# A change to a kernel

A Trainium2 kernel in Tile. Each change is traced through the code before it is run; then its result is given, and at the end why.

## The inputs

From the reference program:

~~~python
D_MODEL = 1024
BATCH = 1
SEQ = 256
DEPTH = 2
GRID_W = 64
CTX_LEN = 256
N_BRANCH = 4
BRANCH_W = 512
GDN_HEADS = 4
GDN_DK = 128
GDN_DV = 128
GDN_CHUNK = 64
SHORT_CONV = 5
CONF_KW = 31
CONF_GROUPS = 4
FFT_GROUPS = 4
SGU_CHUNK = 128
SGU_GROUPS = 4
MOE_GROUPS = 4
MOE_PER_GROUP = 4
N_EXPERTS = MOE_GROUPS * MOE_PER_GROUP
MOE_TOPK = 2
EXPERT_HIDDEN = 512
DN_ALPHA = (2 * DEPTH) ** 0.25
DN_BETA = (8 * DEPTH) ** -0.25
LN_EPS = 1e-6
OFF_Q = 0
OFF_K = OFF_Q + GDN_HEADS * GDN_DK
OFF_V = OFF_K + GDN_HEADS * GDN_DK
OFF_Z = OFF_V + GDN_HEADS * GDN_DV
OFF_A = OFF_Z + GDN_HEADS * GDN_DV
OFF_B = OFF_A + 2 * GDN_HEADS
OFF_CONF = OFF_B + 2 * GDN_HEADS
OFF_FFT = OFF_CONF + 2 * BRANCH_W
OFF_SGU = OFF_FFT + BRANCH_W
OFF_GATE = OFF_SGU + 2 * BRANCH_W
N_IN = OFF_GATE + N_BRANCH * D_MODEL
kernel_name = 'hybrid_gdn_conformer_fnet_sgu_hmoe'
~~~

The reference program's inputs, by name, type and shape:

~~~text
x: float32 [1, 256, 1024]
c: float32 [1, 1024]
ctx: float32 [1, 256, 1024]
c_ctx: float32 [1024]
w_mod: float32 [2, 1024, 6144]
b_mod: float32 [2, 6144]
w_in: float32 [2, 1024, 8720]
b_in: float32 [2, 8720]
gdn_conv_w: float32 [2, 5, 1536]
gdn_a_log: float32 [2, 2, 4]
gdn_dt_bias: float32 [2, 2, 4]
gdn_norm_w: float32 [2, 128]
conf_dw_w: float32 [2, 31, 512]
conf_dw_b: float32 [2, 512]
conf_ln_g: float32 [2, 512]
conf_ln_b: float32 [2, 512]
sgu_ln_g: float32 [2, 512]
sgu_ln_b: float32 [2, 512]
sgu_ws: float32 [2, 4, 128, 128]
sgu_bs: float32 [2, 4, 128]
w_branch: float32 [2, 4, 512, 1024]
w_out: float32 [2, 1024, 1024]
b_out: float32 [2, 1024]
ln1_g: float32 [2, 1024]
ln1_b: float32 [2, 1024]
ln2_g: float32 [2, 1024]
ln2_b: float32 [2, 1024]
router_group_w: float32 [2, 1024, 4]
router_group_b: float32 [2, 4]
router_expert_w: float32 [2, 1024, 16]
router_expert_b: float32 [2, 16]
expert_w_gate: float32 [2, 16, 1024, 512]
expert_w_up: float32 [2, 16, 1024, 512]
expert_w_down: float32 [2, 16, 512, 1024]
~~~

## The kernel

This version passes the check below. Parts that the changes do not touch are left out, as marked.

~~~python
import math
from contextlib import ExitStack
import numpy as np
import concourse.bass as bass
import concourse.tile as tile
from concourse import mybir
F32 = mybir.dt.float32
F32R = mybir.dt.float32r
BF16 = mybir.dt.bfloat16
I32 = mybir.dt.int32
AF = mybir.ActivationFunctionType
ALU = mybir.AluOpType
AX = mybir.AxisListType
P = 128
D = 1024
KD = 8
NL = 2
NE = 16
EH = 512
SEQ = 256
EPS = 1e-6
ALPHA = (2 * NL) ** 0.25
PAIRS = ((0, 3), (1, 2))
STEPS = ((0, 0), (1, 0), (1, 1), (0, 1))
# ... lines 25 to 31 stand in the diff
    for n, w in spec:
        r[n] = (o, w)
        o += w
# ... lines 35 to 42 left out
CONSTF = (("ccsc", 256), ("ct", 512), ("st", 512))
# ... lines 44 to 46 left out
def constants():
# ... lines 48 to 50 left out
    pl = m % 64
# ... lines 52 to 75 left out
    at = 2 * np.pi * ((np.outer(t, t)) % SEQ) / SEQ
# ... lines 77 to 86 left out
def sincos():
    n, d, gw = SEQ, D, 64
    rows = n // gw
    row = np.broadcast_to(np.arange(rows, dtype=np.float32)[:, None], (rows, gw)).reshape(-1)
# ... lines 91 to 97 left out
def layout(i):
# ... lines 99 to 102 left out
    bi, wi = i["b_in"], i["w_in"]
    bcm = np.concatenate([bi[:, :O_AB], bi[:, O_CONF:]], 1).reshape(NL, 68, P).transpose(0, 2, 1)
    cw = i["gdn_conv_w"].reshape(NL, 5, 12, P).transpose(0, 3, 2, 1)
    chn = lambda a: a.reshape(NL, -1, P).transpose(0, 2, 1)
    dw = i["conf_dw_w"].reshape(NL, 31, 4, P).transpose(0, 3, 2, 1)
    bm = np.zeros((NL, P, 3, 512), np.float32)
# ... lines 109 to 111 left out
            for r in range(2):
                bm[:, 32 * g + r, b, :] = i["b_mod"][:, 512 * j:512 * (j + 1)]
    rw = np.concatenate([i["router_group_w"], i["router_expert_w"]], 2).reshape(NL, KD, P, 20).transpose(0, 2, 1, 3)
# ... lines 115 to 121 stand in the diff
                rb=np.concatenate([i["router_group_b"], i["router_expert_b"]], 1))
    f["rows"] = np.concatenate([rows[n] for n, _ in ROWS], 1)
    f["big"] = np.stack([i["ln1_g"], i["ln1_b"], i["ln2_g"], i["ln2_b"]], 1)
    f["sbs"] = i["sgu_bs"].reshape(NL, 512)
    c = constants()
    f["const"], f["constb"], f["constf"] = pack(c, CONST), pack(c, CONSTB), pack(c, CONSTF)
    wall = np.concatenate([wi[:, :, :O_AB], wi[:, :, O_CONF:]], 2)
    f["wch"] = wall.reshape(NL, KD, P, 68, P).transpose(0, 3, 2, 1, 4).reshape(NL, 68, P, D)
    f["wab"] = wi[:, :, O_AB:O_CONF].reshape(NL, KD, P, 16).transpose(0, 2, 1, 3)
    f["wbr"] = i["w_branch"].reshape(NL, 4, 4, P, 4, 2, P).transpose(0, 1, 4, 3, 5, 2, 6).reshape(NL, 4, 4, P, D)
    f["wout"] = i["w_out"].reshape(NL, KD, P, KD, P).transpose(0, 3, 2, 1, 4).reshape(NL, KD, P, D)
    f["wmod"] = i["w_mod"].reshape(NL, 4, 2, P, 12, 512).transpose(0, 4, 1, 3, 2, 5).reshape(NL, 12, 4, P, D)
# ... lines 134 to 149 stand in the diff
    def nm(self, s):
# ... lines 151 to 158 stand in the diff
        if self.dbg is not None and name in self.dbg:
            self.nc.sync.dma_start(self.dbg[name], ap)
    def c(self, n):
        o, w = CO[n]
        return self.const[:, o:o + w]
    def cb(self, n):
        o, w = CB[n]
        return self.constb[:, o:o + w]
    def pp(self, n):
        o, w = PO[n]
        return self.part[:, o:o + w]
    def rr(self, n):
        o, w = RO[n]
        return self.rowt[:, o:o + w]
# ... lines 173 to 179 stand in the diff
                self.layer(l)
    def mm(self, out, lhsT, rhs, start, stop, **k):
        self.nc.tensor.matmul(out, lhsT, rhs, start=start, stop=stop, **k)
    def tr(self, out, in_):
        self.nc.tensor.transpose(out, in_, self.c("ident")[:in_.shape[0], :in_.shape[0]])
    def tt(self, out, a, b, op=ALU.mult, eng=None):
        (eng or self.nc.vector).tensor_tensor(out, a, b, op)
    def act(self, out, in_, func=AF.Copy, **k):
        self.nc.scalar.activation(out, in_, func, **k)
# ... lines 189 to 193 left out
        cbf = self.sb([P, NCB_], "xm")
# ... lines 195 to 205 left out
        self.ones = self.sb([P, P], "ones")
# ... lines 207 to 211 left out
        self.mods = [self.tc.dram_tile([2, 6 * D], F32, name=f"mods{l}") for l in range(NL)]
        self.ys = self.tc.dram_tile([23 * P, D], F32, name="ys")
        zero = self.sb([P, D], "xm")
# ... lines 215 to 222 left out
        hi = self.sb([P, D], "wh", F32R)
        lo = self.sb([P, D], "wl", F32R)
# ... lines 225 to 227 left out
    def mm3(self, out, sh, sl, mh, ml, first, last):
        self.mm(out, sh, mh, first, False)
        self.mm(out, sh, ml, False, False)
        self.mm(out, sl, mh, False, last)
    def proj(self, l, c, nt, tag="mm"):
        hi, lo = self.split(self.wload(self.a["wch"][l, c]))
        pt = self.ps(tag)
# ... lines 235 to 238 left out
    def bias(self, i):
        o = PO["b_cm"][0] + i
        return self.part[:, o:o + 1]
    def modulation(self, l, banks):
        nc = self.nc
        if 0 in banks:
            self.modT[l] = self.sb([P, 6, KD, 2], f"modT{l}")
        mt = self.modT[l]
        for b in banks:
            rows = self.sb([P, 512], "mt")
            bm = self.sb([P, 512], "mt")
            nc.gpsimd.dma_start(bm, self.a["bmod"][l, :, b, :])
            pt = self.ps()
            for kp in range(4):
                ws = [self.wload(self.a["wmod"][l, 4 * b + g, kp]) for g in range(4)]
                for kk in range(2):
                    for g in range(4):
                        self.mm(pt[32 * g:32 * g + 32, :], self.silc[:, 2 * kp + kk, :], ws[g][:, 512 * kk:512 * kk + 512],
                                kp == 0 and kk == 0, kp == 3 and kk == 1, tile_position=(0, 32 * g), skip_group_check=True)
            self.tt(rows, pt, bm, ALU.add)
            for g in range(4):
                j = 4 * b + g
                nc.gpsimd.dma_start(self.mods[l][:, 512 * j:512 * j + 512], rows[32 * g:32 * g + 2, :])
            pt = self.ps()
            for cb in range(4):
                self.tr(pt[:, 128 * cb:128 * cb + 128], rows[:, 128 * cb:128 * cb + 128])
            v = pt.rearrange("p (c m h x) -> p c m h x", c=4, m=2, h=2)
            for m in range(2):
                for hf in range(2):
                    nc.vector.tensor_copy(mt[:, 2 * b + m, 4 * hf:4 * hf + 4, :], v[:, :, m, hf, 0:2])
            if b == 0:
                nc.vector.tensor_scalar(mt[:, 1], mt[:, 1], 1.0, None, op0=ALU.add)
    def modrow(self, l, m, r):
        t = self.sb([P, D], "mrow")
        self.nc.gpsimd.dma_start(t, self.mods[l][r, D * m:D * m + D].partition_broadcast(P))
        return t
    def norm_stats(self, src, tag):
        nc = self.nc
        st = self.sb([P, 2, 6], tag + "bst")
        ag = self.sb([P, 2], tag + "bag")
        rs = self.sb([P, 1], tag + "brs")
        nc.vector.bn_stats(st[:, 0], src[:, 0:512])
        nc.vector.bn_stats(st[:, 1], src[:, 512:1024])
        nc.vector.bn_aggr(ag, st)
        self.act(rs, ag[:, 1:2], AF.Sqrt, bias=self.eps, scale=1.0)
        nc.vector.reciprocal(rs, rs)
        return ag[:, 0:1], rs
    def norm_rows(self, dst, src, tag=""):
        mu, rs = self.norm_stats(src, tag)
        self.nc.vector.tensor_scalar(dst, src, mu, rs, op0=ALU.subtract, op1=ALU.mult)
    def load_h(self, l, tt, dst):
        nc = self.nc
        src = self.hs if l else self.a["h0"]
        nc.gpsimd.dma_start(dst, src[128 * tt:128 * tt + 128, :])
        if l == 0 and tt < 2:
            t = self.sb([P, D], "xm")
            nc.gpsimd.dma_start(t, self.a["pos"][128 * tt:128 * tt + 128, :])
            self.tt(dst, dst, t, ALU.add)
    def mod1(self, l):
        nc = self.nc
        self.xh = self.sb([P, KD, 512], "xh", F32R)
        self.xl = self.sb([P, KD, 512], "xl", F32R)
        for s in (0, 1):
            xs = []
            for u in range(2):
                xn = self.sb([P, D], "xn")
                self.load_h(l, 2 * s + u, xn)
                self.norm_rows(xn, xn, f"m{u}")
                xs.append(xn)
            for k2 in range(4):
                pt = self.ps("mm" if k2 % 2 else "g")
                for kk in range(2):
                    for u in range(2):
                        k = 2 * k2 + kk
                        self.tr(pt[:, 256 * kk + 128 * u:256 * kk + 128 * u + 128], xs[u][:, 128 * k:128 * k + 128])
                xf = self.sb([P, 512], "xf")
                for kk in range(2):
                    k = 2 * k2 + kk
                    src = pt[:, 256 * kk:256 * kk + 256]
                    hi = self.xh[:, k, 256 * s:256 * s + 256]
                    sc, sh = self.modT[l][:, 1, k, s:s + 1], self.modT[l][:, 0, k, s:s + 1]
                    self.act(hi, src, AF.Identity, bias=sh, scale=sc)
                    nc.vector.tensor_scalar(xf[:, 256 * kk:256 * kk + 256], src, sc, sh, op0=ALU.mult, op1=ALU.add)
                k = 2 * k2
                self.tt(self.xl[:, k:k + 2, 256 * s:256 * s + 256], xf.rearrange("p (k t) -> p k t", k=2),
                        self.xh[:, k:k + 2, 256 * s:256 * s + 256].bitcast(F32), ALU.subtract)
    def hilo(self, dst, src, act_src=None):
        self.act(dst[:, 0], src)
        self.tt(dst[:, 1], src, dst[:, 0].bitcast(F32), ALU.subtract)
    def qkv(self, l, last):
# ... lines 329 to 335 stand in the diff
            ntok = 256 * nseg
            for hd in range(4):
                t = 4 * grp + hd
                pt = self.proj(l, t, ntok)
                cb = self.sb([P, 2, 260], "cbuf")
                nc.gpsimd.memset(cb[:, :, 0:2], 0.0)
                nc.gpsimd.memset(cb[:, :, 258:260], 0.0)
                self.act(cb[:, 0:nseg, 2:258], pt.rearrange("p (s t) -> p s t", s=nseg), AF.Identity, bias=self.bias(t), scale=1.0)
                if grp == 2:
                    raw = self.sb([P, 512], "ca")
                else:
                    if hd % 2 == 0:
                        rt = self.sb([P, 2, 512], "raw")
                    raw = rt[:, hd % 2]
                    raws[t] = raw
                o = raw[:, :ntok].rearrange("p (s t) -> p s t", s=nseg)
                nc.vector.tensor_scalar(o, cb[:, 0:nseg, 0:256], cw[:, t, 0:1], None, op0=ALU.mult)
                for k in range(1, 5):
                    nc.vector.scalar_tensor_tensor(o, cb[:, 0:nseg, k:k + 256], cw[:, t, k:k + 1], o, op0=ALU.mult, op1=ALU.add)
                if grp == 2:
                    sv = self.sb([P, 2, 4, 64], "sv")
                    src = raw.rearrange("p (s c i) -> p s c i", s=2, c=4)
                    for a in range(2):
                        p0, p1 = PAIRS[a]
                        self.act(sv[:, :, 2 * a:2 * a + 2, :], src[:, :, p0:p1 + 1:p1 - p0, :], AF.Silu)
                    pt2 = self.ps("g")
# ... lines 362 to 368 stand in the diff
            nseg = 1 if (last and grp == 0) else 2
            ntok = 256 * nseg
            for hd in range(4):
                x = raws[4 * grp + hd][:, :ntok]
                sq = self.sb([P, 512], "sq")
                self.act(sq[:, :ntok], x, AF.Square)
                pt = self.ps("g")
                self.mm(pt[:, :ntok], self.ones, sq[:, :ntok], True, True)
                self.act(sq[:, :ntok], pt[:, :ntok], AF.Sqrt, bias=self.eps if grp else self.epsq, scale=1.0 if grp else 128.0)
                nc.vector.reciprocal(sq[:, :ntok], sq[:, :ntok])
# ... lines 379 to 384 left out
    def ab(self, l):
        nc = self.nc
        w = self.sb([P, KD * 16], "wab")
        nc.gpsimd.dma_start(w, self.a["wab"][l].rearrange("p k n -> p (k n)"))
        wr = self.sb([P, 2, KD * 16], "wabr", F32R)
        self.hilo(wr, w)
        pt = self.ps()
# ... lines 392 to 394 left out
        abT = self.sb([P, 512], "ev")
        self.act(abT[0:16, :], pt[0:16, :])
        pt = self.ps("g")
        for tt in range(4):
            self.tr(pt[:, 16 * tt:16 * tt + 16], abT[0:16, 128 * tt:128 * tt + 128])
        ab = self.sb([P, 4, 16], "ab")
# ... lines 401 to 422 left out
        self.act(b, b, AF.Exp, scale=-1.0)
# ... lines 424 to 427 left out
        for dst, src in ((self.g, g), (self.beta, b)):
# ... lines 429 to 457 left out
        self.nmix = self.sb([P, 2, 4, 4], "nmix")
# ... lines 459 to 462 left out
        for hd in range(4):
# ... lines 464 to 468 left out
    def gdn_base(self):
        nc = self.nc
        U = self.sb([P, 16, 32], "Ux")
        A16 = self.c("A16").rearrange("p (k n) -> p k n", k=2)
        mB16 = self.c("mB16").rearrange("p (k n) -> p k n", k=2)
        for tp in range(4):
            g = self.g[:, tp].rearrange("p (d h) -> p d h", d=2)
            pk = self.kkmat(tp, 1)
            K16 = self.sb([P, 4, 4, 16], "KQ")
# ... lines 478 to 483 left out
            G16 = self.sb([P, 2, 4, 16], "G16")
# ... lines 485 to 489 left out
            E16 = self.sb([P, 2, 4, 16], "E16")
# ... lines 491 to 499 left out
        Q = self.sb([P, 512], "Ux")
        nc.vector.transpose(Q, U.rearrange("p c i -> p (c i)"))
        Qv = Q.rearrange("p (c g r) -> p g c r", c=16, g=2)
        R = self.sb([P, 512], "Ux")
# ... lines 504 to 509 left out
        for i in range(1, 16):
            tmp = self.sb([P, 512], "Ux")[:, 0:2 * i * i].rearrange("p (g c j) -> p g c j", g=2, c=i)
            self.tt(tmp, Qv[:, :, 0:i, i][:, :, None, :].to_broadcast([P, 2, i, i]), Rv[:, :, 0:i, 0:i])
            nc.vector.tensor_reduce(Rv[:, :, 0:i, i], tmp, AX.X, ALU.add)
        RT = self.sb([P, 512], "Ux")
# ... lines 515 to 517 left out
        self.RU = self.sb([P, 16, 32], "RU")
        self.RTU = self.sb([P, 16, 32], "RTU")
        nc.vector.transpose(self.RU.rearrange("p c i -> p (c i)"), R)
        nc.vector.transpose(self.RTU.rearrange("p c i -> p (c i)"), RT)
    def gdn_pair(self, tp, need_o):
# ... lines 523 to 532 left out
        K0 = self.sb([P, 4, 64], "KQ")
        self.tt(K0, pk[:, :, 0, :], self.c("nodiag")[:, None, :].to_broadcast([P, 4, 64]))
        XU = self.sb([P, 512], "XU")
        if need_o:
            r["attnT"] = at = self.sb([P, 512], "attnT")
        p1 = self.ps("g")
        for k in range(nk):
            G = self.sb([P, 4, 64], "G1")
# ... lines 541 to 546 left out
            E = self.sb([P, 4, 64], "E1")
# ... lines 548 to 553 left out
        R, RT = self.sb([P, 512], "Rx"), self.sb([P, 512], "Rx")
        for dst, src in ((R, self.RU), (RT, self.RTU)):
# ... lines 556 to 565 left out
        for s in range(2):
# ... lines 567 to 569 left out
            W = self.sb([P, 512], "W")
            self.tt(W.rearrange("p (x i) -> p x i", x=8), pt.rearrange("p (x i) -> p x i", x=8), lvl[:, s, None, :].to_broadcast([P, 8, 64]))
            if s == 0:
                p1 = self.ps("g")
                blockmm(p1, lambda x: (RT, W), True)
                p2 = self.ps("g")
                blockmm(p2, lambda x: (W, RT), True)
                Rn, RTn = self.sb([P, 512], "R"), self.sb([P, 512], "RT")
                self.act(Rn, p1)
                nc.vector.tensor_copy(RTn, p2)
                R, RT = Rn, RTn
            else:
                p2 = self.ps("g")
                blockmm(p2, lambda x: (W, RT) if x < 4 else (RT, W), True)
                ZT = self.sb([P, 512], "ZT")
# ... lines 585 to 587 left out
        for hd in range(4):
            kt = self.sb([P, 2, 64], "ktmp")
            nc.gpsimd.tensor_scalar(kt, self.qk[:, hd, seg, 2 * pr:2 * pr + 2, 0, :], 1.0, None, op0=ALU.mult)
            self.tr(pk2[:, 128 * hd:128 * hd + 128], kt.rearrange("p c i -> p (c i)"))
        r["ktok"] = self.sb([P, 512], "ktok")
        self.act(r["ktok"], pk2)
        return r
    def gdn_scan(self, seg, prs, S, need_o, need_s):
        nc = self.nc
        for s in range(4):
            pr, hfF = STEPS[s]
            R = prs[pr]
            tp = 2 * seg + pr
            hf = (hfF, 1 - hfF)
# ... lines 602 to 608 stand in the diff
                    for d in range(2):
                        kT = self.qk[:, hd, seg, 2 * pr + hf[d], 0, :]
                        self.mm(pa[sls[d], 128 * hd:128 * hd + 128], kT, S[:, d, hd, :], True, True, tile_position=(0, 64 * hf[d]))
# ... lines 612 to 618 stand in the diff
                for d in range(2):
                    c = 256 * d + 64 * hd
                    self.mm(pb[sls[d], 128 * hd:128 * hd + 128], R["ZT"][sls[d], c:c + 64], t1[sls[d], 128 * hd:128 * hd + 128], True, True,
                            tile_position=(64 * hf[d], 64 * hf[d]))
            vn = self.sb([P, 512], "vn")
            self.act(vn, pb)
            if need_s or s < 3:
                vns = self.sb([P, 512], "vns")
                for hd in range(4):
                    c = slice(128 * hd, 128 * hd + 128)
                    self.act(vns[:, c], pb[:, c], AF.Copy, scale=self.emix[:, hfF, tp, hd:hd + 1])
            if need_o and not first:
# ... lines 631 to 635 left out
                tmp = self.sb([P, 512], "tmp")
# ... lines 637 to 639 left out
            if need_s or s < 3:
                if first:
                    S = self.sb([P, 2, 4, 128], "S")
                for d in range(2):
# ... lines 644 to 647 left out
                    if first:
                        nc.vector.tensor_copy(S[:, d].rearrange("p h v -> p (h v)"), pd)
                    else:
                        for hd in range(4):
                            nc.vector.scalar_tensor_tensor(S[:, d, hd, :], S[:, d, hd, :], self.egl[:, hf[d], tp, 4 * d + hd:4 * d + hd + 1],
                                                           pd[:, 128 * hd:128 * hd + 128], op0=ALU.mult, op1=ALU.add)
            if need_o:
                po = self.ps("g")
                for hd in range(4):
                    for d in range(2):
# ... lines 658 to 664 stand in the diff
                    self.tt(o, po, tmp, ALU.add)
                else:
                    o2 = self.sb([P, 512], "o2")
                    self.tt(o2, po, tmp, ALU.add)
                    self.tt(o, o, o2, ALU.add, eng=nc.gpsimd)
# ... lines 670 to 676 stand in the diff
            prs = [self.gdn_pair(2 * seg + pr, need_o) for pr in range(2)]
            S = self.gdn_scan(seg, prs, S, need_o, seg == 1)
            self.dump(f"S{l}", S)
    def rms_z(self, l, nt):
        nc = self.nc
        T = nt // 128
# ... lines 683 to 694 stand in the diff
            pt = self.proj(l, 12 + hd, nt)
            z = self.sb([P, 512], "zt")[:, :nt]
# ... lines 697 to 703 stand in the diff
            pv = p2[:, :nt].rearrange("p (s c i) -> p s c i", s=T // 2, c=4)
            for s in range(T // 2):
                for a in range(2):
                    p0, p1 = PAIRS[a]
                    sl = slice(p0, p1 + 1, p1 - p0)
                    nc.vector.scalar_tensor_tensor(xv[:, s, sl, :], pv[:, s, 2 * a:2 * a + 2, :], self.pp("norm_w"), zv[:, s, sl, :],
                                                   op0=ALU.mult, op1=ALU.mult)
            b = self.sb([P, 2, 512], "br", F32R)
            self.hilo(b[:, :, :nt], x)
            br.append(b)
        return br
# ... lines 715 to 720 stand in the diff
        nc.vector.tensor_scalar(hb, self.part[:, o0:o0 + 4], 0.5, None, op0=ALU.mult)
        br = []
        for c in range(4):
            pa = self.proj(l, 16 + c, nt)
            a = self.sb([P, 512], "ca")[:, :nt]
            self.act(a, pa, AF.Identity, bias=self.bias(16 + c), scale=1.0)
            pg = self.proj(l, 20 + c, nt)
            th = self.sb([P, 512], "cth")[:, :nt]
            self.act(th, pg, AF.Tanh, bias=hb[:, c:c + 1], scale=0.5)
            cb = self.sb([P, 2, 286], "cbuf2")
            nc.gpsimd.memset(cb[:, :, 0:15], 0.0)
            nc.gpsimd.memset(cb[:, :, 271:286], 0.0)
            s3 = lambda t: t.rearrange("p (s t) -> p s t", s=ns)
            nc.vector.scalar_tensor_tensor(cb[:, :ns, 15:271], s3(th), 1.0, s3(a), op0=ALU.add, op1=ALU.mult)
            x = self.sb([P, 512], "cacc")[:, :nt]
            nc.vector.tensor_scalar(s3(x), cb[:, :ns, 0:256], dw[:, c, 0:1], None, op0=ALU.mult)
            for k in range(1, 31):
                nc.vector.scalar_tensor_tensor(s3(x), cb[:, :ns, k:k + 256], dw[:, c, k:k + 1], s3(x), op0=ALU.mult, op1=ALU.add)
            self.act(x, x, AF.Identity, bias=self.pp("dw_b")[:, c:c + 1], scale=0.5)
            pm = self.ps()[:, :nt]
            self.mm(pm, self.ones, x, True, True)
            nc.vector.scalar_tensor_tensor(x, pm, -1.0 / 128, x, op0=ALU.mult, op1=ALU.add)
            sq = self.sb([P, 512], "sq")[:, :nt]
            self.act(sq, x, AF.Square)
            pv = self.ps()[:, :nt]
            self.mm(pv, self.ones, sq, True, True)
# ... lines 747 to 755 stand in the diff
        nc = self.nc
        cs = self.sb([P, 256], "ccsc")
        nc.gpsimd.dma_start(cs, self.a["constf"][:, 0:256])
        ctst = self.sb([P, 4, 256], "ctst")
        nc.gpsimd.dma_start(ctst.rearrange("p k t -> p (k t)"), self.a["constf"][:, 256:1280])
        ct, st = ctst[:, 0:2], ctst[:, 2:4]
        br = []
        for c in range(4):
            pt = self.proj(l, 24 + c, nt)
            x = self.sb([P, 512], "ca")[:, :nt]
            self.act(x, pt, AF.Identity, bias=self.bias(24 + c), scale=1.0)
            p2 = self.ps()
            for s in range(nt // 256):
                p1 = self.ps()
                for u in range(2):
                    t0 = 256 * s + 128 * u
                    self.mm(p1[:, 256 * u:256 * u + 256], x[:, t0:t0 + 128], cs, True, True)
                A = self.sb([P, 2, 256], "fA")
                self.act(A.rearrange("p u n -> p (u n)"), p1)
                o = p2[:, 256 * s:256 * s + 256]
                for u in range(2):
                    self.mm(o, A[:, u, 0:128], ct[:, u, :], u == 0, False)
                    self.mm(o, A[:, u, 128:256], st[:, u, :], False, u == 1)
            b = self.sb([P, 2, 512], "br", F32R)
            self.hilo(b[:, :, :nt], p2[:, :nt])
            br.append(b)
        return br
# ... lines 783 to 793 stand in the diff
        br = []
        for c in range(4):
            vln = self.sb([P, 4, 128], "vln")
            pt = self.proj(l, 32 + c, nt)
            v = self.sb([P, 512], "ca")[:, :nt]
            self.act(v, pt, AF.Gelu_apprx_tanh, bias=self.bias(32 + c), scale=1.0)
            p2 = self.ps()
            for tt in range(T):
                self.tr(p2[:, 128 * tt:128 * tt + 128], v[:, 128 * tt:128 * tt + 128])
# ... lines 803 to 814 left out
            u = self.sb([P, 512], "ca")[:, :nt]
# ... lines 816 to 819 left out
            x = self.sb([P, 512], "ev")[:, :nt]
            xv = x.rearrange("p (t q) -> p t q", t=T)
            nc.vector.scalar_tensor_tensor(xv, p1[:, :nt].rearrange("p (t q) -> p t q", t=T), self.pp("sln_g")[:, c:c + 1],
                                           sbs[:, c, None, :].to_broadcast([P, T, 128]), op0=ALU.mult, op1=ALU.add)
            self.tt(x, x, u)
            b = self.sb([P, 2, 512], "br", F32R)
# ... lines 826 to 828 left out
    def merge(self, l, i, br, nt, first):
        nc = self.nc
        for dt in range(8):
            if dt % 2 == 0:
                bh, bl = self.split(self.wload(self.a["wbr"][l, i, dt // 2]))
            pg = self.proj(l, 36 + 8 * i + dt, nt)
            th = self.sb([P, 512], "cth")[:, :nt]
            self.act(th, pg, AF.Tanh, bias=self.hbg[:, 8 * i + dt:8 * i + dt + 1], scale=0.5)
            pp = self.ps()[:, :nt]
            for k in range(4):
                s = slice(512 * (dt % 2) + 128 * k, 512 * (dt % 2) + 128 * k + 128)
                self.mm3(pp, bh[:, s], bl[:, s], br[k][:, 0, :nt], br[k][:, 1, :nt], k == 0, k == 3)
            m = self.merged[:, dt, :nt]
            if first:
                nc.vector.scalar_tensor_tensor(m, th, 1.0, pp, op0=ALU.add, op1=ALU.mult)
            else:
                t = self.sb([P, 512], "mt")[:, :nt]
# ... lines 846 to 855 stand in the diff
        ns = ntt // 2
        mh = self.sb([P, KD, 512], "xh", F32R)
        ml = self.sb([P, KD, 512], "xl", F32R)
        for k in range(KD):
            self.act(mh[:, k, :nt], self.merged[:, k, :nt])
            self.tt(ml[:, k, :nt], self.merged[:, k, :nt], mh[:, k, :nt].bitcast(F32), ALU.subtract)
        g1, b1 = self.bigrows(l, 0)
        s1 = self.sb([P, KD, 2], "ys1")
        s2 = self.sb([P, KD, 2], "ys2")
        m2 = self.modT[l][:, 2]
        nc.vector.tensor_scalar(s1, m2, 0.5, None, op0=ALU.mult)
        self.tt(s2, m2, self.pp("b_out")[:, :, None].to_broadcast([P, KD, 2]))
        yT = self.sb([P, KD, 512], "yT")
        for dt in range(KD):
            wh, wl = self.split(self.wload(self.a["wout"][l, dt]))
            pt = self.ps()[:, :nt]
            for k in range(KD):
                s = slice(128 * k, 128 * k + 128)
                self.mm3(pt, wh[:, s], wl[:, s], mh[:, k, :nt], ml[:, k, :nt], k == 0, k == KD - 1)
            for s in range(ns):
                self.act(yT[:, dt, 256 * s:256 * s + 256], pt[:, 256 * s:256 * s + 256], AF.Identity, scale=s1[:, dt, s:s + 1], bias=s2[:, dt, s:s + 1])
        rw = self.pp("rw").rearrange("p (k n) -> p k n", k=KD)
        self.h = self.sb([P, 4, D], "h")
        plog = self.ps("g")
        for tt in range(ntt):
            r = tt // 2
            if tt % 2 == 0:
                m3, m4 = self.modrow(l, 3, r), self.modrow(l, 4, r)
                nc.vector.tensor_scalar(m4, m4, 1.0, None, op0=ALU.add)
            h1 = self.h[:, tt]
            self.load_h(l, tt, h1)
            x = self.sb([P, D], "xm")
            for q in range(2):
                pt = self.ps()
                for k in range(4):
                    self.tr(pt[:, 128 * k:128 * k + 128], yT[:, 4 * q + k, 128 * tt:128 * tt + 128])
                c = slice(512 * q, 512 * q + 512)
                nc.vector.scalar_tensor_tensor(x[:, c], h1[:, c], ALPHA, pt, op0=ALU.mult, op1=ALU.add)
            xn = self.sb([P, D], "xn")
            self.norm_rows(xn, x, f"a{tt % 2}")
            self.tt(xn, xn, g1)
            self.tt(h1, xn, b1, ALU.add)
            xm = self.sb([P, D], "xm")
# ... lines 899 to 902 left out
            hT = self.sb([P, KD, P], "h2Tt")
# ... lines 904 to 912 left out
    def route(self, l, ntt):
        nc = self.nc
        T = ntt
        pt = self.plog
        lg = self.sb([P, 4, 20], "lg")
        v = nc.vector
        v.tensor_tensor(lg[:, :T], pt[:, :20 * T].rearrange("p (t n) -> p t n", t=T), self.rr("rb")[:, None, :].to_broadcast([P, T, 20]), ALU.add)
# ... lines 920 to 923 left out
        f4 = self.c("first4")[:, None, :].to_broadcast([P, T, 4])
# ... lines 925 to 939 left out
        tmp = self.sb([P, 4, 16], "rt16")[:, :T]
# ... lines 941 to 951 left out
        e2, rc = s1("re2"), s1("rrc")
        v.tensor_tensor(e2, v2, v1, ALU.subtract)
        nc.scalar.activation(e2, e2, AF.Exp)
        v.tensor_scalar(rc, e2, 1.0, None, op0=ALU.add)
# ... lines 956 to 966 left out
        for tt in range(T):
# ... lines 968 to 979 left out
        ov, o2 = self.sb([P, 16], "ov"), self.sb([P, 16], "ov2")
        v.tensor_scalar(ov, cnt, 128.5, None, op0=ALU.is_gt)
# ... lines 982 to 985 left out
        t3 = self.sb([P, 16, 16], "rt3")
# ... lines 987 to 992 left out
        big = self.sb([P, 4, 16], "bigp")[:, :T]
        v.tensor_scalar(big, pos, 127.5, None, op0=ALU.is_gt)
# ... lines 995 to 1001 left out
        self.slot = self.sb([P, 2, 4], "slot", I32)
# ... lines 1003 to 1005 left out
        of = self.sb([P, 2, 8], "of")
# ... lines 1007 to 1012 left out
        self.of = of
# ... lines 1014 to 1017 left out
    def slot_tokens(self, posm, T):
        nc = self.nc
        oh = self.sb([P, 4, P], "oh", BF16)[:, :T]
        nc.vector.tensor_tensor(oh, self.c("iota")[:, None, :].to_broadcast([P, T, P]), posm[:, :, None].to_broadcast([P, T, P]), ALU.is_equal)
        pt = self.ps("g")
        tb = self.cb("tokid").rearrange("p (t c) -> p t c", t=4)
        for tt in range(T):
# ... lines 1025 to 1030 left out
    def expert_tile(self, ix, wsrc, ydst):
        nc = self.nc
        xe = self.sb([P, D], "xe")
        nc.gpsimd.indirect_dma_start(out=xe, out_offset=None, in_=self.h2s[:, :], in_offset=bass.IndirectOffsetOnAxis(ap=ix[:, :1], axis=0))
        xh = self.sb([P, KD, P], "xTh", F32R)
        xl = self.sb([P, KD, P], "xTl", F32R)
# ... lines 1037 to 1045 left out
        for n in ("expert_w_gate", "expert_w_up"):
            pt = self.ps()
            for u in range(4):
                wh, wl = self.split(self.wload2(wsrc(n, u)))
                for kk in range(2):
                    k = 2 * u + kk
                    s = slice(512 * kk, 512 * kk + 512)
                    self.mm3(pt, xh[:, k, :], xl[:, k, :], wh[:, s], wl[:, s], k == 0, k == KD - 1)
            pgu.append(pt)
        hid = self.sb([P, EH], "hid")
        self.act(hid, pgu[0], AF.Silu)
        self.tt(hid, hid, pgu[1])
# ... lines 1058 to 1079 stand in the diff
        nc, tc = self.nc, self.tc
        T = ntt
        def wsrc(e, dyn):
            def f(n, u):
                a = self.a[n][l, bass.ds(e, 1)].rearrange("o r n -> (o r) n") if dyn else self.a[n][l, e]
                if n == "expert_w_down":
                    return a[128 * u:128 * u + 128, :]
                return a[256 * u:256 * u + 256, :].rearrange("(k p) n -> p k n", p=P)
            return f
        for e in range(NE):
            ix = self.slot_tokens(self.posm[:, :T, e], T)
            self.expert_tile(ix, wsrc(e, False), self.ys[P * e:P * e + P, :])
        nov = nc.values_load(self.novi[0:1, 0:1], min_val=0, max_val=8)
        for j in range(7 if T == 4 else 3):
            with tc.If(nov > j):
                ev = nc.values_load(self.ofi[0:1, 0, j:j + 1], engines=[mybir.EngineType.SP], min_val=0, max_val=NE - 1)
                eV = nc.values_load(self.ofi[0:1, 0, j:j + 1], engines=[mybir.EngineType.DVE], min_val=0, max_val=NE - 1)
                pj = self.sb([P, 4], "pj")[:, :T]
                nc.vector.tensor_scalar(pj, self.posm[:, :T, bass.ds(eV, 1)].rearrange("p t o -> p (t o)"), self.of[:, 1, j:j + 1], None, op0=ALU.subtract)
                ix = self.slot_tokens(pj, T)
                self.expert_tile(ix, wsrc(ev, True), self.ys[P * (NE + j):P * (NE + j + 1), :])
        g2, b2 = self.bigrows(l, 2)
        for tt in range(T):
            r = tt // 2
            if tt % 2 == 0:
                m5 = self.modrow(l, 5, r)
            ya, yb = self.sb([P, D], "xe"), self.sb([P, D], "xe")
            for i, y in enumerate((ya, yb)):
                nc.gpsimd.indirect_dma_start(out=y, out_offset=None, in_=self.ys[:, :], in_offset=bass.IndirectOffsetOnAxis(ap=self.slot[:, i, tt:tt + 1], axis=0))
            self.act(ya, ya, AF.Copy, scale=self.wt[:, tt, 0:1])
            nc.vector.scalar_tensor_tensor(ya, yb, self.wt[:, tt, 1:2], ya, op0=ALU.mult, op1=ALU.add)
            self.tt(ya, ya, m5)
            nc.vector.scalar_tensor_tensor(ya, self.h[:, tt], ALPHA, ya, op0=ALU.mult, op1=ALU.add)
            xn = self.sb([P, D], "xm")
            self.norm_rows(xn, ya, f"c{tt % 2}")
            self.tt(xn, xn, g2)
            self.tt(xn, xn, b2, ALU.add)
# ... lines 1117 to 1122 stand in the diff
        nt, ntt = (256, 2) if last else (512, 4)
        self.part = self.sb([P, NP_], "part")
        nc.gpsimd.dma_start(self.part, self.a["part"][l])
        self.rowt = self.sb([P, NR_], "rowt")
        nc.gpsimd.dma_start(self.rowt, self.a["rows"][l].partition_broadcast(P))
        self.hbg = self.sb([P, 32], "hbg")
        o0 = PO["b_cm"][0] + 36
# ... lines 1130 to 1150 stand in the diff
    arrs = layout({k: np.asarray(v) for k, v in inputs.items()})
    nc = bacc.Bacc("TRN2", target_bir_lowering=False, num_devices=1)
    arrays, a = {}, {}
    for n, v in arrs.items():
        arrays[f"in_{n}_dram"] = v
        a[n] = nc.dram_tensor(f"in_{n}_dram", v.shape, mybir.dt.from_np(v.dtype), kind="ExternalInput").ap()
    out = nc.dram_tensor("out_0_dram", (SEQ, D), F32, kind="ExternalOutput").ap()
# ... lines 1158 to 1160 left out
    return np.asarray(r.results[0]["out_0_dram"]).reshape(1, SEQ, D)
~~~

## The check

Each version is built for the chip and then run in the instruction-level simulator with its race detector on. The run must end, and the outputs must be finite and agree with the reference within bounds. A version can fail by a data race, a semaphore race, a deadlock, NaN or inf, wrong values, a read of memory that it has not written, or a refusal by the build. The simulator fills memory that was never written with NaN and refuses most reads of bytes that still belong to an earlier tile. Tile gives a tile its slot at its first write; tiles of one tag take their slots in the order in which the code first writes them, while other ready work may be reordered; a deadlock over slots is found when the kernel is built.

## Change 1, to the kernel above

~~~diff
--- before.py
+++ after.py
@@ -25,7 +25,7 @@
 O_Q, O_K, O_V, O_Z, O_AB, O_CONF, O_FFT, O_SGU, O_GATE, O_END = (
     0, 512, 1024, 1536, 2048, 2064, 3088, 3600, 4624, 8720)
 PART = (("b_cm", 68), ("conv_w", 60), ("norm_w", 1), ("dw_w", 124), ("dw_b", 4), ("cln_g", 4), ("cln_b", 4),
-        ("sln_g", 4), ("sln_b", 4), ("b_out", 8), ("rw", 160), ("wsT", 512))
+        ("sln_g", 4), ("sln_b", 4), ("b_out", 8), ("rw", 160))
 ROWS = (("dt", 8), ("alog", 8), ("b_ab", 16), ("rb", 20))
 def offsets(spec):
     o, r = 0, {}
@@ -115,7 +115,8 @@
     wsT = i["sgu_ws"].transpose(0, 3, 1, 2)
     part = dict(b_cm=bcm, conv_w=cw, norm_w=i["gdn_norm_w"][:, :, None], dw_w=dw, dw_b=chn(i["conf_dw_b"]),
                 cln_g=chn(i["conf_ln_g"]), cln_b=chn(i["conf_ln_b"]), sln_g=chn(i["sgu_ln_g"]), sln_b=chn(i["sgu_ln_b"]),
-                b_out=chn(i["b_out"]), rw=rw, wsT=wsT)
+                b_out=chn(i["b_out"]), rw=rw)
+    f["wsT"] = wsT.reshape(NL, P, 512)
     f["bmod"] = bm
     f["part"] = np.concatenate([part[n].reshape(NL, P, w) for n, w in PART], 2)
     rows = dict(dt=i["gdn_dt_bias"].reshape(NL, 8), alog=i["gdn_a_log"].reshape(NL, 8), b_ab=bi[:, O_AB:O_CONF],
@@ -134,16 +135,18 @@
     for n in ("expert_w_gate", "expert_w_up", "expert_w_down"):
         f[n] = i[n]
     return {k: np.ascontiguousarray(v) for k, v in f.items()}
+F4, M2, D2 = 5, 5, 6
 class Build:
-    RINGS = dict(w=("w", 4), wh=("wh", 2), wl=("wl", 2), xh=("xh", 1), xl=("xl", 1),
-                 **{n: ("f4", 5) for n in ("br", "raw", "xn", "xm", "xe", "xTh", "xTl", "hidT", "ye", "h2Tt", "ctst")},
-                 ktok=("ktok", 2), mrow=("f4", 5), E1=("e1", 4), G1=("e1", 4), G16=("e1", 4), E16=("e1", 4),
-                 **{n: ("d2", 5) for n in ("W", "R", "RT", "t1", "vn", "tmp", "o2", "KQ", "Rx", "hid", "Ux", "vns", "rt3", "oh")},
-                 XU=("XU", 2), attnT=("attnT", 2), ZT=("ZT", 2),
-                 **{n: ("m2", 5) for n in ("sq", "vln", "sbs", "ccsc", "sv", "ca", "cth", "mt", "cacc", "zt", "xf", "ev", "wab", "wabr")},
-                 fA=("m2", 5), cbuf=("cb", 2), cbuf2=("cb", 2),
-                 qk=("t16", 1), h=("t16", 1), vtok=("t8a", 1), rows2=("t8a", 1), opair=("t8b", 1),
-                 merged=("merged", 1), yT=("merged", 1))
+    RINGS = dict(w=("w", 4), wh=("wh", 2), wl=("wl", 2),
+                 **{n: ("f4", F4) for n in ("br", "raw", "xn", "xm", "xe", "ye", "h2Tt", "ctst", "mrow", "row")},
+                 **{n: ("m2", M2) for n in ("sq", "vln", "sbs", "ccsc", "sv", "ca", "cth", "mt", "cacc", "zt", "xf", "ev", "wab", "wabr",
+                                            "fA", "oh", "wsT", "rt3")},
+                 cbuf=("cb", 2), cbuf2=("cb", 2))
+    RINGS_G = dict(vo=("vo", 6), E1=("e1", 4), G1=("e1", 4), G16=("e1", 4), E16=("e1", 4),
+                   **{n: ("d2", D2) for n in ("W", "R", "RT", "t1", "vn", "tmp", "o2", "KQ", "Rx", "Ux", "vns", "XU")},
+                   attnT=("attnT", 2), ZT=("ZT", 2), ktok=("ktok", 2), S=("S", 1), qk=("qk", 1), cx=("cx", 1), RU=("RU", 1), RTU=("RTU", 1))
+    RINGS_X = dict(xh=("xh", 1), xl=("xl", 1), merged=("merged", 1), yT=("merged", 1))
+    RINGS_W = dict(w2=("w2", 6), xTh=("xTh", 2), xTl=("xTl", 2), hid=("hid", 2), hidTh=("hidTh", 2), hidTl=("hidTl", 2), h=("h", 1))
     def __init__(self, tc, a, out, dbg=None):
         self.tc, self.nc, self.a, self.out, self.dbg = tc, tc.nc, a, out, dbg
         self.n = 0
@@ -151,8 +154,15 @@
         self.n += 1
         return f"{s}_{self.n}"
     def sb(self, shape, tag, dtype=F32):
-        ring, bufs = self.RINGS.get(tag, (tag, 1))
-        return self.pool.tile(list(shape), dtype, tag=ring, name=self.nm(tag), bufs=bufs)
+        pool = self.base
+        for rings, pl in ((self.RINGS_G, self.poolG), (self.RINGS_X, self.poolX), (self.RINGS_W, self.poolW)):
+            if tag in rings:
+                pool = pl
+                break
+        else:
+            rings = self.RINGS
+        ring, bufs = rings.get(tag, (tag, 1))
+        return pool.tile(list(shape), dtype, tag=ring, name=self.nm(tag), bufs=bufs)
     def ps(self, tag="mm"):
         return self.psum.tile([P, 512], F32, tag=tag, name=self.nm("ps" + tag), bufs=4)
     def dump(self, name, ap):
@@ -173,7 +183,9 @@
     def run(self):
         tc = self.tc
         with ExitStack() as ctx:
-            self.pool = ctx.enter_context(tc.tile_pool(name="sb", bufs=1))
+            self.base = ctx.enter_context(tc.tile_pool(name="sb", bufs=1))
+            self.poolX = ctx.enter_context(tc.tile_pool(name="x", bufs=1))
+            self.poolG = self.poolW = None
             self.psum = ctx.enter_context(tc.tile_pool(name="ps", bufs=4, space=bass.MemoryType.PSUM))
             self.setup()
             for l in range(NL):
@@ -329,7 +341,7 @@
         nc = self.nc
         cw = self.pp("conv_w").rearrange("p (t k) -> p t k", t=12)
         self.qk = self.sb([P, 4, 2, 4, 2, 64], "qk")
-        self.vtok = self.sb([P, 4, 512], "vtok")
+        self.vtok = [self.sb([P, 512], "vo") for _ in range(4)]
         raws = {}
         for grp in (1, 0, 2):
             nseg = 1 if (last and grp == 0) else 2
@@ -362,7 +374,8 @@
                     svf = sv.rearrange("p s c i -> p (s c i)")
                     for tt in range(4):
                         self.tr(pt2[:, 128 * tt:128 * tt + 128], svf[:, 128 * tt:128 * tt + 128])
-                    self.act(self.vtok[:, :, 128 * hd:128 * hd + 128], pt2.rearrange("p (t d) -> p t d", t=4))
+                    for tt in range(4):
+                        self.act(self.vtok[tt][:, 128 * hd:128 * hd + 128], pt2[:, 128 * tt:128 * tt + 128])
                 else:
                     self.act(raw[:, :ntok], raw[:, :ntok], AF.Silu)
         for grp in (1, 0):
@@ -602,7 +615,7 @@
             sls = [slice(64 * x, 64 * x + 64) for x in hf]
             first = S is None
             if first:
-                t1 = self.vtok[:, tp]
+                t1 = self.vtok[tp]
             else:
                 pa = self.ps("g")
                 for hd in range(4):
@@ -612,7 +625,7 @@
                 t1 = self.sb([P, 512], "t1")
                 for hd in range(4):
                     c = slice(128 * hd, 128 * hd + 128)
-                    nc.vector.scalar_tensor_tensor(t1[:, c], pa[:, c], self.nmix[:, hfF, tp, hd:hd + 1], self.vtok[:, tp, c],
+                    nc.vector.scalar_tensor_tensor(t1[:, c], pa[:, c], self.nmix[:, hfF, tp, hd:hd + 1], self.vtok[tp][:, c],
                                                    op0=ALU.mult, op1=ALU.add)
             pb = self.ps("g")
             for hd in range(4):
@@ -658,7 +671,9 @@
                         c = 256 * d + 64 * hd
                         self.mm(po[sls[d], 128 * hd:128 * hd + 128], R["attnT"][sls[d], c:c + 64], vn[sls[d], 128 * hd:128 * hd + 128], True, True,
                                 tile_position=(64 * hf[d], 64 * hf[d]))
-                o = self.op[:, tp]
+                if s < 2:
+                    self.op[tp] = self.sb([P, 512], "vo")
+                o = self.op[tp]
                 if first:
                     self.act(o, po)
                 elif s < 2:
@@ -670,7 +685,7 @@
         return S
     def gdn(self, l, last):
         self.gdn_base()
-        self.op = self.sb([P, 4, 512], "opair")
+        self.op = {}
         S = None
         for seg in (1, 0):
             need_o = not (last and seg == 1)
@@ -683,12 +698,12 @@
         ss = self.sb([P, 4, 4], "oss")[:, :T]
         for tp in range(T):
             sq = self.sb([P, 512], "sq")
-            self.act(sq, self.op[:, tp], AF.Square)
+            self.act(sq, self.op[tp], AF.Square)
             nc.vector.tensor_reduce(ss[:, tp], sq.rearrange("p (h v) -> p h v", h=4), AX.X, ALU.add)
         self.act(ss, ss, AF.Sqrt, bias=self.eps, scale=1.0 / 128)
         nc.vector.reciprocal(ss, ss)
         for tp in range(T):
-            ov = self.op[:, tp].rearrange("p (h v) -> p h v", h=4)
+            ov = self.op[tp].rearrange("p (h v) -> p h v", h=4)
             self.tt(ov, ov, ss[:, tp, :, None].to_broadcast([P, 4, 128]))
         br = []
         for hd in range(4):
@@ -697,7 +712,7 @@
             self.act(z, pt, AF.Silu, bias=self.bias(12 + hd), scale=1.0)
             p2 = self.ps("g")
             for tp in range(T):
-                self.tr(p2[:, 128 * tp:128 * tp + 128], self.op[:, tp, 128 * hd:128 * hd + 128])
+                self.tr(p2[:, 128 * tp:128 * tp + 128], self.op[tp][:, 128 * hd:128 * hd + 128])
             x = self.sb([P, 512], "ev")[:, :nt]
             xv = x.rearrange("p (s c i) -> p s c i", s=T // 2, c=4)
             zv = z.rearrange("p (s c i) -> p s c i", s=T // 2, c=4)
@@ -715,6 +730,7 @@
     def conformer(self, l, nt):
         nc = self.nc
         ns = nt // 256
+        self.cx = self.sb([P, 4, 512], "cx")
         dw = self.pp("dw_w").rearrange("p (c k) -> p c k", c=4)
         hb = self.sb([P, 4], "hb")
         o0 = PO["b_cm"][0] + 20
@@ -747,9 +763,12 @@
             self.act(sq, pv, AF.Sqrt, bias=self.eps, scale=1.0 / 128)
             nc.vector.reciprocal(sq, sq)
             self.tt(x, x, sq)
-            self.act(x, x, AF.Silu, bias=self.pp("cln_b")[:, c:c + 1], scale=self.pp("cln_g")[:, c:c + 1])
+            self.act(self.cx[:, c, :nt], x, AF.Silu, bias=self.pp("cln_b")[:, c:c + 1], scale=self.pp("cln_g")[:, c:c + 1])
+    def conf_br(self, l, nt):
+        br = []
+        for c in range(4):
             b = self.sb([P, 2, 512], "br", F32R)
-            self.hilo(b[:, :, :nt], x)
+            self.hilo(b[:, :, :nt], self.cx[:, c, :nt])
             br.append(b)
         return br
     def fourier(self, l, nt):
@@ -783,11 +802,13 @@
     def sgu(self, l, nt):
         nc = self.nc
         T = nt // 128
-        wsT = self.pp("wsT").rearrange("p (g q) -> p g q", g=4)
+        wst = self.sb([P, 512], "wsT")
+        nc.gpsimd.dma_start(wst, self.a["wsT"][l])
+        wsT = wst.rearrange("p (g q) -> p g q", g=4)
         sbs = self.sb([P, 4, 128], "sbs")
         nc.gpsimd.dma_start(sbs.rearrange("p g q -> p (g q)"), self.a["sbs"][l].partition_broadcast(P))
         pw = self.ps()
-        self.mm(pw, self.ones, self.pp("wsT"), True, True)
+        self.mm(pw, self.ones, wst, True, True)
         pwv = pw.rearrange("p (g q) -> p g q", g=4)
         for c in range(4):
             nc.vector.scalar_tensor_tensor(sbs[:, c], pwv[:, c], self.pp("sln_b")[:, c:c + 1], sbs[:, c], op0=ALU.mult, op1=ALU.add)
@@ -846,10 +867,10 @@
                 nc.vector.scalar_tensor_tensor(t, th, 1.0, pp, op0=ALU.add, op1=ALU.mult)
                 self.tt(m, m, t, ALU.add)
     def bigrows(self, l, i):
-        t = self.sb([P, 2, D], "rows2")
-        for k in range(2):
-            self.nc.gpsimd.dma_start(t[:, k], self.a["big"][l, i + k].partition_broadcast(P))
-        return t[:, 0], t[:, 1]
+        ts = [self.sb([P, D], "row") for _ in range(2)]
+        for k, t in enumerate(ts):
+            self.nc.gpsimd.dma_start(t, self.a["big"][l, i + k].partition_broadcast(P))
+        return ts
     def mix_out(self, l, ntt):
         nc = self.nc
         nt = 128 * ntt
@@ -1058,22 +1079,23 @@
         pt = self.ps("g")
         for k in range(4):
             self.tr(pt[:, 128 * k:128 * k + 128], hid[:, 128 * k:128 * k + 128])
-        hT = self.sb([P, 2, 512], "hidT", F32R)
-        self.act(hT[:, 0], pt)
-        self.tt(hT[:, 1], pt, hT[:, 0].bitcast(F32), ALU.subtract)
+        hh, hl = self.sb([P, 512], "hidTh", F32R), self.sb([P, 512], "hidTl", F32R)
+        self.act(hh, pt)
+        self.tt(hl, pt, hh.bitcast(F32), ALU.subtract)
         py = [self.ps(), self.ps()]
         for k in range(4):
             wh, wl = self.split(self.wload2(wsrc("expert_w_down", k)))
             s = slice(128 * k, 128 * k + 128)
             for n in range(2):
                 c = slice(512 * n, 512 * n + 512)
-                self.mm3(py[n], hT[:, 0, s], hT[:, 1, s], wh[:, c], wl[:, c], k == 0, k == 3)
+                self.mm3(py[n], hh[:, s], hl[:, s], wh[:, c], wl[:, c], k == 0, k == 3)
         y = self.sb([P, D], "ye")
         for n in range(2):
             self.act(y[:, 512 * n:512 * n + 512], py[n])
         nc.scalar.dma_start(ydst, y)
     def wload2(self, src):
-        t = self.sb([P, D], "w")
+        self.wi += 1
+        t = self.sb([P, D], "w" if self.wi % 5 < 2 else "w2")
         self.nc.sync.dma_start(t if len(src.shape) == 2 else t.rearrange("p (k n) -> p k n", k=2), src)
         return t
     def moe(self, l, ntt):
@@ -1117,6 +1139,7 @@
             dst = self.out if l == NL - 1 else self.hs
             nc.gpsimd.dma_start(dst[128 * tt:128 * tt + 128, :], xn)
     modT = {}
+    wi = 0
     def layer(self, l):
         nc = self.nc
         last = l == NL - 1
@@ -1130,21 +1153,27 @@
         nc.vector.tensor_scalar(self.hbg, self.part[:, o0:o0 + 32], 0.5, None, op0=ALU.mult)
         if l == 0:
             self.modulation(0, (0,))
-        self.mod1(l)
-        self.qkv(l, last)
-        self.ab(l)
-        self.gdn(l, last)
-        if l == 0:
-            self.modulation(0, (1, 2))
-        self.merged = self.sb([P, KD, 512], "merged")
-        for i, fn in ((2, self.fourier), (1, self.conformer), (3, self.sgu), (0, self.rms_z)):
-            br = fn(l, nt)
-            self.merge(l, i, br, nt, i == 2)
-        self.mix_out(l, ntt)
-        if l == 0:
-            self.modulation(1, (0, 1, 2))
-        self.route(l, ntt)
-        self.moe(l, ntt)
+        tc = self.tc
+        with tc.tile_pool(name=f"g{l}", bufs=1) as self.poolG:
+            self.mod1(l)
+            self.qkv(l, last)
+            self.ab(l)
+            self.gdn(l, last)
+            self.conformer(l, nt)
+            self.merged = self.sb([P, KD, 512], "merged")
+            self.merge(l, 2, self.fourier(l, nt), nt, True)
+            if l == 0:
+                self.modulation(0, (1, 2))
+            self.merge(l, 3, self.sgu(l, nt), nt, False)
+            self.merge(l, 1, self.conf_br(l, nt), nt, False)
+            br = self.rms_z(l, nt)
+        with tc.tile_pool(name=f"w{l}", bufs=1) as self.poolW:
+            self.merge(l, 0, br, nt, False)
+            self.mix_out(l, ntt)
+            if l == 0:
+                self.modulation(1, (0, 1, 2))
+            self.route(l, ntt)
+            self.moe(l, ntt)
 def kernel(**inputs):
     import concourse.bacc as bacc
     from concourse.bass_utils import run_bass_kernel_spmd as _run
~~~

### Trace

1. Hunks in order.
- `PART` loses `wsT`; `layout` makes `f["wsT"]` of [NL, 128, 512].
- Ring tables split over `base`, `poolX`, `poolG` and `poolW`. `f4` (5 slots) gains `row` and loses `xTh`, `xTl`, `hidT`. `d2` gets 6 slots and takes in `XU`. `m2` (5) gains `oh`, `wsT`, `rt3`.
- `sb` picks the pool by tag; `run` opens `base` and `poolX`.
- `vtok` becomes four [P,512] tiles of `vo` (6 slots); the evacuation becomes four copies; the scan reads `self.vtok[tp]`.
- `op` becomes a dict of `vo` tiles.
- `conformer` writes `self.cx`; `conf_br` makes the `br` tiles.
- `sgu` loads `wst` by DMA.
- `bigrows` returns two `row` tiles instead of one `rows2`.
- The expert tile uses `hidTh`/`hidTl`; `wload2` alternates `w` and `w2`.
- `layer` opens pool g, then pool w, and reorders the branches.

2. `wsT`. `wsT = i["sgu_ws"].transpose(0, 3, 1, 2)` reshaped to [NL, P, 512] is the layout the old `part` packing used. `kernel` loops over `arrs.items()`, so `a["wsT"]` exists. `wst` is written by the DMA before `self.mm(pw, self.ones, wst, ...)`. Offsets of the other `PART` entries hold, since `wsT` stood last. No fault here.

3. Pool lookup. Could a tag reach a pool that is `None` or closed? G tags (`vo`, `KQ`, `cx`, `qk`, `S`) are requested in qkv, gdn and conformer, all inside the g block. W tags (`w2`, `xTh`, `hid`, `h`) occur in mix_out and the experts, inside the w block. `setup` uses `xm` and the like, which are base. `rms_z` runs inside g and reads `op` there; its `br` tiles lie in base, so they survive into `merge(l, 0, ...)`. Lookup is consistent.

4. `vo` with 6 slots. Layer 0, seg 1: vtok 0..3 hold four; `STEPS` gives pr 0 at s=0 and pr 1 at s=1, so op[2] and op[3] fill six. Steps s=2, 3 read vtok[3], vtok[2] and reuse op by `if s < 2`. Seg 0 then asks for op[0] and op[1]; vtok[2] and vtok[3] are dead, so two slots come free, given that a slot comes from a free pool rather than by strict rotation. The passing text needs that already: in `mix_out` m3 and m4 stay live over two trips while more than five `f4` tiles pass. Layer 1: no op in seg 1, 4 + 2 = 6. This fits.

5. `d2` with 6 slots and XU inside. In `gdn_pair` at s == 0: XU, R, RT, W, then Rn, RTn make six if K0 is finished. K0 is a source for XU work in lines left out. Six fits on that reading; the use of XU in unprinted lines cannot be settled. In the scan t1, vn, vns, tmp, o2 come to five at most.

6. `m2` in `sgu`: wst and sbs persist; vln, then v, u and x. With v dead after its transposes, wst, sbs, vln, u, x come to five. It fits on printed lines. `fourier` keeps cs plus x and A, which is small.

7. `f4` in `fourier`: `ctst` and four `br` tiles make five, as many as there are slots. `conf_br`, `sgu` and `rms_z` each hold four `br`, consumed by their merge before the next set needs all slots. No trouble.

8. `f4` in `mix_out`. Which tiles are live at once? `g1, b1 = self.bigrows(l, 0)` now makes two `row` tiles, both in `f4`: slots 1 and 2. They are read in each trip by `self.tt(xn, xn, g1)` and `self.tt(h1, xn, b1, ALU.add)`, so they last until tt = 3.
At tt = 0: `m3, m4 = self.modrow(l, 3, r), self.modrow(l, 4, r)`, tag `mrow`, also `f4`: slots 3 and 4. Both are built for use over two trips. Their consuming lines fall in 899 to 912, left out, but nothing before `xm` reads m3, and m4 gets its `+1` for that later use.
`load_h` in layer 0 takes `t` ("xm"): slot 5, freed after its add into h1.
`x = self.sb([P, D], "xm")`: slot 5, written by the two scalar_tensor_tensor ops.
`xn = self.sb([P, D], "xn")`: a sixth tile. Its first write is `tensor_scalar(dst, src, mu, rs, ...)` with src = x.

9. Can any of the five be released before that write?
- x: the same instruction reads it, so its release follows the write of xn.
- g1 and b1: their readers take xn or its product, so they come after.
- m3 and m4: their modulation of the normed rows comes after h1 is made from xn.
Old `br` tiles are gone, and their absence gives no sixth slot, because F4 = 5. Could a first write move later, such as b1's DMA? First writes of one tag go in code order, and `row`, `row`, `mrow`, `mrow` all precede x and xn. So xn waits for a slot that only instructions behind xn's own write can free. This is a cycle. Before the change `rows2` had ring `t8a`, and the count here was m3, m4, x, xn = 4.

10. Tail of `moe`: g2, b2, m5, ya, yb make five; yb dies at the scalar_tensor_tensor, then xn ("xm") takes its slot. That place fits.

11. Space. Old rings: `rows2`/`vtok` 8 KiB, `opair` 8, `t16` 16, XU 4, and so on; new g pool: vo 12, e1 4, d2 12, attnT 4, ZT 4, ktok 4, S 4, qk 16, cx 8, RU and RTU 4, giving 72 KiB. The w pool is 24+8+8+4+4+4+16 = 68 KiB and shares that range. Base plus X with the named rings is about 114.5 KiB, and `part` shrinks by 2 KiB. The named total equals the old one within about a KiB, so no refusal for space is indicated.

12. Expert weights: `hh` and `hl` are F32R tiles written by act and tensor_tensor as before, and `wi = 0` is a class attribute, so `self.wi += 1` works. Operands are legal.

13. Weighing. The one certain fault is the `f4` ring in `mix_out`: g1, b1, m3, m4, x hold all five slots while xn needs a sixth. It follows on every schedule, already in layer 0 at tt = 0, and a slot cycle is found at build, before any value is computed. The forecast is a deadlock.

Verdict before the run: it deadlocks (chance of passing: 4 in 100).

### Result

The version deadlocked.

~~~text
DeadlockException: Deadlock detected!
Tile part_2445_11221 (needed by I-11222, InstDMACopy from kernel.py::1148) is waiting for a slot of tag 'part' of pool 'sb' (bufs=1); all of that tag's slots are held by part_11_99.
Tile rowt_2446_11223 (needed by I-11224, InstDMACopy from kernel.py::1150) is waiting for a slot of tag 'rowt' of pool 'sb' (bufs=1); all of that tag's slots are held by rowt_12_101.
Tile cbuf_2502_11483 (needed by I-11484, InstMemset from kernel.py::353) is waiting for a slot of tag 'cb' of pool 'sb' (bufs=2); all of that tag's slots are held by cbuf_2491_11400, cbuf_2497_11442.
Tile w2_1218_6631 (needed by I-6632, InstDMACopy from kernel.py::1099) is waiting for a slot of tag 'w2' of pool 'w0' (bufs=6); all of that tag's slots are held by w2_1181_6496, w2_1184_6508, w2_1187_6520, w2_1197_6557, w2_1200_6569, w2_1209_6595.
Tile w_1079_6110 (needed by I-6111, InstDMACopy from kernel.py::232) is waiting for a slot of tag 'w' of pool 'sb' (bufs=4); all of that tag's slots are held by w_1075_6094, w_1076_6096, w_1077_6098, w_1078_6100.
Tile xn_1015_5855 (needed by I-5864, InstTensorScalarPtr from kernel.py::300) is waiting for a slot of tag 'f4' of pool 'sb' (bufs=5); all of that tag's slots are held by mrow_1009_5833, mrow_1010_5835, row_970_5558, row_971_5559, xm_1012_5842.
If the tiles on a line above must be live at the same time, raise bufs= for their tag or give some of them another tag.
  line 1187, in kernel: with tile.TileContext(nc) as tc:
~~~

## Trying a fix

Steps 8 and 9 found it: in the message's f4 line, row_970, row_971, mrow_1009, mrow_1010 and xm_1012 hold the five slots, and xn_1015 waits. The repair takes the two rows out of f4; the xTh ring, idle throughout `mix_out`, has two slots of their size.

~~~diff
--- before.py
+++ after.py
@@ -139,5 +139,5 @@
 class Build:
     RINGS = dict(w=("w", 4), wh=("wh", 2), wl=("wl", 2),
-                 **{n: ("f4", F4) for n in ("br", "raw", "xn", "xm", "xe", "ye", "h2Tt", "ctst", "mrow", "row")},
+                 **{n: ("f4", F4) for n in ("br", "raw", "xn", "xm", "xe", "ye", "h2Tt", "ctst", "mrow")},
                  **{n: ("m2", M2) for n in ("sq", "vln", "sbs", "ccsc", "sv", "ca", "cth", "mt", "cacc", "zt", "xf", "ev", "wab", "wabr",
                                             "fA", "oh", "wsT", "rt3")},
@@ -147,5 +147,5 @@
                    attnT=("attnT", 2), ZT=("ZT", 2), ktok=("ktok", 2), S=("S", 1), qk=("qk", 1), cx=("cx", 1), RU=("RU", 1), RTU=("RTU", 1))
     RINGS_X = dict(xh=("xh", 1), xl=("xl", 1), merged=("merged", 1), yT=("merged", 1))
-    RINGS_W = dict(w2=("w2", 6), xTh=("xTh", 2), xTl=("xTl", 2), hid=("hid", 2), hidTh=("hidTh", 2), hidTl=("hidTl", 2), h=("h", 1))
+    RINGS_W = dict(w2=("w2", 6), xTh=("xTh", 2), row=("xTh", 2), xTl=("xTl", 2), hid=("hid", 2), hidTh=("hidTh", 2), hidTl=("hidTl", 2), h=("h", 1))
     def __init__(self, tc, a, out, dbg=None):
         self.tc, self.nc, self.a, self.out, self.dbg = tc, tc.nc, a, out, dbg
~~~

In `mix_out`, m3, m4, x and xn now need four of five f4 slots. Both row pairs use pool w: g1 and b1 die before the experts need `xTh`, and g2 and b2 follow the last expert, so no cycle arises. Each row is 4 KiB, like `xTh`, so no space is added. The remaining risk is a second fault in the routing, the experts or layer 1, which the deadlock hid; passing is likely. Chance of passing: 83 in 100.

The patched version passed the check.

The run confirms that taking `row` out of `f4` cures the deadlock and that no second fault lay behind it in the check; the patched version was not run on a chip. The rest of the change stays. The first two experts' `xTh` tiles wait for the last readers of g1 and b1, and g2 and b2 wait for `xTh` slots that the experts release.

## Why change 1 failed

The check's rule decides the case: a tile gets its slot at its first write, and tiles of one tag are first written in code order. A slot that can be released only after an instruction that depends on that write never comes free while the write waits for it. The last readers of m3 and m4 stand in left-out lines, behind the write of xn in the code and on values made from xn, and the message lists both tiles as holders. Before the change `rows2` had ring `t8a`, which kept both rows out of `f4`.

On a chip. The build stops while the instructions are being ordered, so no program exists and nothing reaches a chip.

The trace in hindsight. Steps 8 and 9 decided it: they named the waiting tile and its five holders, and placed them in layer 0 at tt = 0, which the numbering bears out (the `pos` tile falls between `mrow_1010` and `xm_1012`, and two PSUM tiles before `xn_1015`). Step 9's claim on the readers of m3 and m4 and step 5's count for XU rested on left-out lines; the holder list supports the first, and the patched version, which keeps D2 at 6, supports the second. Step 10's count of five in `moe` was not reached by the failing run, and the patched version, with g2 and b2 out of `f4`, does not test it.

To carry over. When a change moves long-lived tiles into a shared ring, count at each first write every tile of that ring whose last use cannot run before that write, the source of the writing instruction included, and compare with the slots.
